# A change to a kernel

A Trainium2 kernel in Tile for eight cores. Each change is traced through the code before it is run; then its result is given, and at the end why.

## The inputs

From the reference program:

~~~python
D_MODEL = 1024
BATCH = 1
SEQ = 1024
DEPTH = 2
N_A_LAYERS = DEPTH // 2
N_B_LAYERS = DEPTH - N_A_LAYERS
M_EXPAND = 2
M_D_INNER = M_EXPAND * D_MODEL
M_HEADDIM = 64
M_HEADS = M_D_INNER // M_HEADDIM
M_GROUPS = 4
M_D_STATE = 128
M_D_CONV = 4
M_CHUNK = 128
M_CONV_DIM = M_D_INNER + 2 * M_GROUPS * M_D_STATE
M_IN_DIM = 2 * M_D_INNER + 2 * M_GROUPS * M_D_STATE + M_HEADS
SB_HEAD_DIM = 64
SB_HEADS = D_MODEL // SB_HEAD_DIM
SB_WIDTH = SB_HEADS * SB_HEAD_DIM
SB_BLOCK = 128
EPS = 1e-6
kernel_name = 'yoco_mamba2_stickbreaking_adaln'
_drawn_inputs = setup_float32
def setup_float32(seed: int = 0) -> dict:
    key = jax.random.key(0)
    ks = jax.random.split(key, 24)
    f32 = jnp.float32
    def nrm(k, shape, fan_in, mult=1.0):
        return jax.random.normal(k, shape, f32) * (mult * fan_in ** -0.5)
    def gain(k, shape):
        return 1.0 + 0.05 * jax.random.normal(k, shape, f32)
    def small(k, shape):
        return 0.01 * jax.random.normal(k, shape, f32)
    x = jax.random.normal(ks[0], (BATCH, SEQ, D_MODEL), f32)
    c = jax.random.normal(ks[1], (BATCH, D_MODEL), f32)
    ada_w = nrm(ks[2], (DEPTH, D_MODEL, 3 * D_MODEL), D_MODEL, 0.5)
    ada_b = small(ks[3], (DEPTH, 3 * D_MODEL))
    norm_g = gain(ks[4], (DEPTH, D_MODEL))
    m_in_w = nrm(ks[5], (N_A_LAYERS, D_MODEL, M_IN_DIM), D_MODEL)
    m_conv_w = nrm(ks[6], (N_A_LAYERS, M_D_CONV, M_CONV_DIM), M_D_CONV)
    m_conv_b = small(ks[7], (N_A_LAYERS, M_CONV_DIM))
    dt0 = jnp.exp(jax.random.uniform(ks[8], (N_A_LAYERS, M_HEADS), f32,
                                     np.log(1e-3).astype(np.float32), np.log(1e-1).astype(np.float32)))
    m_dt_bias = dt0 + jnp.log(-jnp.expm1(-dt0))
    m_a_log = jnp.log(jax.random.uniform(ks[9], (N_A_LAYERS, M_HEADS), f32, 1.0, 16.0))
    m_d = 1.0 + 0.1 * jax.random.normal(ks[10], (N_A_LAYERS, M_HEADS), f32)
    m_norm_g = gain(ks[11], (N_A_LAYERS, M_D_INNER))
    m_out_w = nrm(ks[12], (N_A_LAYERS, M_D_INNER, D_MODEL), M_D_INNER)
    kv_ada_w = nrm(ks[13], (D_MODEL, 2 * D_MODEL), D_MODEL, 0.5)
    kv_ada_b = small(ks[14], (2 * D_MODEL,))
    kv_norm_g = gain(ks[15], (D_MODEL,))
    kv_w = nrm(ks[16], (D_MODEL, 2 * SB_WIDTH), D_MODEL)
    sb_in_w = nrm(ks[17], (N_B_LAYERS, D_MODEL, 2 * SB_WIDTH), D_MODEL)
    sb_out_w = nrm(ks[18], (N_B_LAYERS, SB_WIDTH, D_MODEL), SB_WIDTH)
    final_g = gain(ks[19], (D_MODEL,))
    return {'x': x, 'c': c, 'ada_w': ada_w, 'ada_b': ada_b, 'norm_g': norm_g,
            'm_in_w': m_in_w, 'm_conv_w': m_conv_w, 'm_conv_b': m_conv_b,
            'm_dt_bias': m_dt_bias, 'm_a_log': m_a_log, 'm_d': m_d,
            'm_norm_g': m_norm_g, 'm_out_w': m_out_w,
            'kv_ada_w': kv_ada_w, 'kv_ada_b': kv_ada_b, 'kv_norm_g': kv_norm_g, 'kv_w': kv_w,
            'sb_in_w': sb_in_w, 'sb_out_w': sb_out_w, 'final_g': final_g}
def setup_float32(seed=0):
    import zlib
    import numpy as np
    out = dict(_drawn_inputs(seed))
    spreads = {}
    factors = {'ada_b': 4.536,
     'm_conv_b': 8.0,
     'm_d': 2.99,
     'm_norm_g': 3.998,
     'kv_ada_b': 8.0,
     'kv_norm_g': 7.829}
    for name, (base, spread) in spreads.items():
        noise = np.random.default_rng([zlib.crc32(name.encode()), seed]).standard_normal(out[name].shape)
        drawn = base * np.exp(spread * noise) if base else spread * noise
        out[name] = __import__('jax').numpy.asarray(drawn.astype(out[name].dtype))
    for name, factor in factors.items():
        out[name] = (out[name] * factor).astype(out[name].dtype)
    return out
def setup_inputs():
    return {k: jnp.asarray(v).astype(jnp.bfloat16) for k, v in setup_float32(0).items()}
~~~

## The kernel

This version passes the check below.

~~~python
import itertools
from contextlib import ExitStack
import concourse.bass as bass
from concourse import mybir
from concourse.libnrt import PhysicalAddress
from concourse.replica_groups import get_dma_mask_from_physical, logical_to_physical_core_id
BF = mybir.dt.bfloat16
F32 = mybir.dt.float32
F16 = mybir.dt.float16
ACT = mybir.ActivationFunctionType
ALU = mybir.AluOpType
GROUPS = [list(range(8))]
EPS = 1e-6
NLE = "natural_log_exp_and_others"
SILU = "silu_and_others"
SPLUS = "softplus"
def input_shard_spec():
    eight = ("core_a", "core_b", "hbm")
    return {
        "c": (None, eight),
        "ada_w": (None, eight, None),
        "kv_ada_w": (eight, None),
    }
def kernel(tc, ins, outs):
    with tc.manual_schedule(engines={mybir.EngineType.Activation}):
        body(tc, ins, outs)
def interleave(*gens):
    live = [[g, n] for g, n in gens]
    while live:
        for item in list(live):
            for _ in range(item[1]):
                try:
                    next(item[0])
                except StopIteration:
                    live.remove(item)
                    break
def run(g):
    for _ in g:
        pass
def body(tc, ins, outs):
    nc = tc.nc
    out = outs[0]
    pid = nc.partition_id()
    grp = pid // 2
    V, S, P, T = nc.vector, nc.scalar, nc.gpsimd, nc.tensor
    es = ExitStack()
    with es:
        cst = es.enter_context(tc.sbuf_pool(name="cst", bufs=1))
        ps = es.enter_context(tc.psum_pool(name="ps", bufs=1))
        esa = ExitStack()
        pa = esa.enter_context(tc.sbuf_pool(name="pa", bufs=1))
        def psum(shape, dt=F32, tag="mm"):
            return ps.tile(shape, dt, tag=tag, bufs={"mm": 3, "pac": 2, "aux": 1, "tr": 2}[tag], name=tag)
        def sb(shape, dt=BF, name=None, pool=None):
            return (pool or cst).tile(shape, dt, name=name)
        def tt(o, a, b, op, eng=None):
            return (eng or V).tensor_tensor(out=o, in0=a, in1=b, op=op)
        def act(o, i, f, **kw):
            return S.activation(out=o, in_=i, func=f, **kw)
        def mm(o, l, r, st, sp, **kw):
            return T.matmul(o, l, r, start=st, stop=sp, **kw)
        def exchange(dst, src, nm, repeat=None, rearrange=None):
            with tc.collective(replica_groups=GROUPS, shared_outs=[dst], sems=1, stream=nm) as cc:
                (s,) = cc.sems
                inc = cc.remote_dma_broadcast_einops(dst, src, remote_sem=s, repeat=repeat, rearrange=rearrange)
                cc.wait_inc(s, inc, acquire=[dst])
        def gather_on_rank0(dst, src, nm):
            with tc.collective(replica_groups=GROUPS, shared_outs=[dst], sems=1, stream=nm) as cc:
                (sem,) = cc.sems
                for arm in tc.SwitchCoreId([mybir.EngineType.Pool]):
                    rank = arm.logical % 8
                    phys = [logical_to_physical_core_id(arm.logical - rank + r, arm.node_id_4) for r in range(8)]
                    to = PhysicalAddress.from_phys(phys[0], node_id=arm.node_id_4)
                    masks = [get_dma_mask_from_physical(p, phys[0]) for p in phys]
                    cc.remote_dma(dst[:, rank, :], src, remote_sem=sem, pid=to.pnc, routing_id=to.rid, dma_engine_mask=masks[rank])
                    if rank == 0:
                        cc.wait_inc(sem, sum(bin(m).count("1") for m in masks), acquire=[dst])
        def pair_share(dst, src, nm):
            with tc.collective(replica_groups=GROUPS, shared_outs=[dst], sems=1, stream=nm) as cc:
                (sem,) = cc.sems
                for arm in tc.SwitchCoreId([mybir.EngineType.Pool]):
                    rank = arm.logical % 8
                    phys = [logical_to_physical_core_id(arm.logical - rank + r, arm.node_id_4) for r in range(8)]
                    inc = 0
                    for r in (rank, rank ^ 1):
                        to = PhysicalAddress.from_phys(phys[r], node_id=arm.node_id_4)
                        cc.remote_dma(dst[:, rank % 2, :], src, remote_sem=sem, pid=to.pnc, routing_id=to.rid,
                                      dma_engine_mask=get_dma_mask_from_physical(phys[rank], phys[r]))
                        inc += bin(get_dma_mask_from_physical(phys[r], phys[rank])).count("1")
                    cc.wait_inc(sem, inc, acquire=[dst])
        pe = esa.enter_context(tc.sbuf_pool(name="pe", bufs=1))
        ccol = sb([128, 1], BF, "ccol")
        xnat = sb([128, 1024], BF, "xnat", pe)
        adaA = sb([128, 2048], BF, "adaA", pe)
        adaB = sb([128, 6144], BF, "adaB", pa)
        prm = [sb([64, 128], BF, f"prm{i}", pe) for i in range(2)]
        S.dma_start(out=ccol[:], in_=ins["c"].rearrange("a p -> p a"))
        nc.sync.dma_start(out=adaA[:], in_=ins["ada_w"][0, :, 0:2048])
        for q in range(2):
            nc.sync.dma_start(out=xnat[64 * q:64 * q + 64, :], in_=ins["x"][0][bass.ds(pid * 64 + 512 * q, 64), :])
        nc.sync.dma_start(out=prm[0][0:48, :], in_=ins["ada_b"].rearrange("l (a p) -> (l a) p", p=128))
        nc.sync.dma_start(out=prm[0][48:64, :], in_=ins["norm_g"].rearrange("l (a p) -> (l a) p", p=128))
        cwr = ins["m_conv_w"][0]
        bc0 = grp * 128 + (pid % 2) * 512
        conv_cols = [pid * 256, pid * 256 + 128, bc0 + 2048]
        rows = [
            (0, ins["kv_ada_b"].rearrange("(a p) -> a p", p=128), 16),
            (16, ins["kv_norm_g"].rearrange("(a p) -> a p", p=128), 8),
            (24, ins["m_norm_g"].rearrange("l (a p) -> (l a) p", p=128), 16),
            (40, ins["final_g"].rearrange("(a p) -> a p", p=128), 8),
        ] + [(48 + 4 * i, cwr[:, bass.ds(c0, 128)], 4) for i, c0 in enumerate(conv_cols)]
        mw = ins["m_in_w"][0].rearrange("(k p) n -> p k n", p=128)
        wBCD = pa.tile([128, 8, 132], BF, name="wBCD")
        wX = pa.tile([128, 8, 256], BF, name="wX")
        wZ = pa.tile([128, 8, 256], BF, name="wZ")
        nc.sync.dma_start(out=wBCD[:, :, 0:128], in_=mw[:, :, bass.ds(bc0 + 4096, 128)])
        for r0, src, n in rows:
            nc.sync.dma_start(out=prm[1][r0:r0 + n, :], in_=src)
        nc.sync.dma_start(out=wBCD[:, :, 128:132], in_=mw[:, :, bass.ds(pid * 4 + 5120, 4)])
        cb = sb([128, 3], BF, "cb")
        nc.sync.dma_start(out=cb[:, 0:2], in_=ins["m_conv_b"][0][bass.ds(pid * 256, 256)].rearrange("(c p) -> p c", p=128))
        nc.sync.dma_start(out=cb[:, 2:3], in_=ins["m_conv_b"][:, bass.ds(bc0 + 2048, 128)].rearrange("a p -> p a"))
        hp3 = sb([128, 3, 4], BF, "hp3")
        for i, n in enumerate(["m_dt_bias", "m_a_log", "m_d"]):
            nc.sync.dma_start(out=hp3[:, i, :], in_=ins[n][0:1, bass.ds(pid * 4, 4)].broadcast_to([128, 4]))
        load_late = lambda: (
            nc.sync.dma_start(out=wX[:], in_=mw[:, :, bass.ds(pid * 256 + 2048, 256)]),
        )
        dtb, alog, dsk = hp3[:, 0, :], hp3[:, 1, :], hp3[:, 2, :]
        ident = sb([128, 128], BF, "ident")
        ones = sb([128, 128], BF, "ones")
        nones = sb([128, 128], F16, "nones")
        smask = sb([128, 128], BF, "smask")
        o1024 = sb([128, 128], BF, "o1024")
        o512 = sb([128, 128], BF, "o512")
        triU = sb([128, 128], BF, "triU")
        ntriI = sb([128, 128], F16, "ntriI")
        epsc = sb([128, 1], F32, "epsc")
        V.memset(ones[:], 1.0)
        V.memset(nones[:], -1.0)
        V.memset(o1024[:], 1.0 / 1024)
        V.memset(o512[:], 1.0 / 512)
        V.memset(epsc[:], EPS)
        P.affine_select(out=ident[:], in_=ones[:], pattern=[[1, 128]], compare_op=ALU.is_equal, fill=0.0, base=0, channel_multiplier=-1)
        P.affine_select(out=triU[:], in_=ones[:], pattern=[[1, 128]], compare_op=ALU.is_ge, fill=0.0, base=0, channel_multiplier=-1)
        ntriU = sb([128, 128], BF, "ntriU")
        P.affine_select(out=ntriU[:], in_=nones[:], pattern=[[1, 128]], compare_op=ALU.is_ge, fill=0.0, base=0, channel_multiplier=-1)
        P.affine_select(out=ntriI[:], in_=nones[:], pattern=[[-1, 128]], compare_op=ALU.is_ge, fill=0.0, base=0, channel_multiplier=1)
        P.memset(smask[:], 0.0)
        P.affine_select(out=smask[:], in_=smask[:], pattern=[[1, 128]], compare_op=ALU.is_gt, fill=-1e30, base=0, channel_multiplier=-1)
        nmask = sb([128, 4, 128], BF, "nmask")
        P.memset(nmask[:], 0.0)
        P.affine_select(out=nmask[:], in_=nmask[:], pattern=[[0, 4], [1, 128]], compare_op=ALU.is_ge, fill=-1e30, base=0, channel_multiplier=-1)
        S.preload_act_table_set(SILU)
        cact = sb([128, 1], BF, "cact")
        act(cact[:], ccol[:], ACT.Silu)
        S.preload_act_table_set(NLE)
        vec = sb([128, 64], F32, "vec")
        pcol = sb([128, 128], F32, "pcol")
        recs = {}
        def ada_part(src, lo, n, nm):
            pt = psum([128, n], F32, "pac")
            for i in range(n):
                mm(pt[:, i:i + 1], src[:, i * 128:(i + 1) * 128], cact[:], True, True)
            part = sb([128, n], F32, "part" + nm)
            V.tensor_copy(out=part[:], in_=pt[:])
            rec = recs[nm] = sb([128, 8, n], F32, "rec" + nm)
            exchange(rec[:], part[:], "ada" + nm, repeat="R p f -> S p R f")
            if nm == "a":
                V.tensor_copy(out=wX[0:1, 0, 0:1], in_=part[0:1, 0:1])
                load_late()
            V.tensor_reduce(out=vec[:, lo:lo + n], in_=rec[:].rearrange("p r f -> p f r"), axis=mybir.AxisListType.X, op=ALU.add)
            tt(vec[:, lo:lo + n], vec[:, lo:lo + n], pcol[:, lo:lo + n], ALU.add)
        def warm(n, src):
            pw = psum([128, 512], tag="pac")
            for _ in range(n):
                mm(pw[:], ident[:], src, True, True)
        def mk_gs(scale_lo, g_lo, nm):
            t = sb([128, 8], F32, "gs" + nm)
            V.scalar_tensor_tensor(out=t[:], in0=vec[:, scale_lo:scale_lo + 8], scalar=1.0, in1=pcol[:, g_lo:g_lo + 8], op0=ALU.add, op1=ALU.mult)
            return t
        xT = sb([128, 2, 8, 64], BF, "xT")
        px = psum([128, 8, 128], BF, "aux")
        for j in range(8):
            T.transpose(px[:, j, :], xnat[:, j * 128:(j + 1) * 128], ident[:])
        for q in range(2):
            V.tensor_copy(out=xT[:, q], in_=px[:, :, 64 * q:64 * q + 64])
        def norm_T(src, pool, nm):
            sq = pool.tile([128, 8, 64], BF, name="sq" + nm)
            tt(sq[:], src, src, ALU.mult)
            pm = psum([128, 64], F32, "aux")
            for j in range(8):
                mm(pm[:], o1024[:], sq[:, j, :], j == 0, j == 7)
            r = pool.tile([128, 64], F32, name="r" + nm)
            act(r[:], pm[:], ACT.Ln, bias=epsc[:])
            act(r[:], r[:], ACT.Exp, scale=-0.5)
            return r
        def bc8(r):
            return r[:].unsqueeze(1).broadcast_to([128, 8, 64])
        def gather_T(src, dst, nm):
            for j in range(0, 8, 4):
                exchange(dst[j // 4][:], src[:, j:j + 4, :], f"g{nm}{j}", repeat="R p j t -> S p j R t")
        hA = [[cst.tile([128, 4, 8, 64], BF, name=f"hA{q}{i}") for i in range(2)] for q in range(2)]
        xn = [sb([128, 8, 64], BF, f"xn{q}") for q in range(2)]
        pp = psum([128, 2, 64], BF, "tr")
        T.transpose(pp[:, 0, :], prm[0][:], ident[0:64, 0:64])
        V.tensor_copy(out=pcol[:, 0:48], in_=pp[:, 0, 0:48])
        V.tensor_copy(out=pcol[:, 64:80], in_=pp[:, 0, 48:64])
        for q in range(2):
            r = norm_T(xT[:, q], cst, f"x{q}")
            tt(xn[q][:], xT[:, q], bc8(r), ALU.mult)
        with tc.high_priority():
            ada_part(adaA, 0, 16, "a")
            gsA = mk_gs(8, 64, "A")
            for q in range(2):
                for j in range(8):
                    if j % 2:
                        act(xn[q][:, j, :], xn[q][:, j, :], ACT.Identity, scale=gsA[:, j:j + 1], bias=vec[:, j:j + 1])
                    else:
                        V.tensor_scalar(out=xn[q][:, j, :], in0=xn[q][:, j, :], scalar1=gsA[:, j:j + 1], scalar2=vec[:, j:j + 1], op0=ALU.mult, op1=ALU.add)
                gather_T(xn[q], hA[q], f"x{q}")
        warm(5, xn[0][:].rearrange("p j t -> p (j t)"))
        V.tensor_copy(out=wZ[0:1, 0, 0:1], in_=xn[1][0:1, 7, 0:1])
        nc.sync.dma_start(out=wZ[:], in_=mw[:, :, bass.ds(pid * 256, 256)])
        pp2 = psum([128, 64], BF, "tr")
        T.transpose(pp2[:, 0:60], prm[1][0:60], ident[0:60, 0:60])
        V.tensor_copy(out=pcol[:, 48:64], in_=pp2[:, 0:16])
        V.tensor_copy(out=pcol[:, 80:124], in_=pp2[:, 16:60])
        cwf = pcol[:, 112:124].rearrange("p (i j) -> p i j", i=3)
        def cols(h, k, t0, n):
            return h[k // 4][:, k % 4, t0 // 64:(t0 + n) // 64, :].rearrange("p a t -> p (a t)")
        def gated(t, ap):
            P.tensor_copy(out=t[0:1, 0, 0:1], in_=ap)
        wO = pa.tile([128, 16, 1024], BF, name="wO")
        wK = sb([128, 8, 128], BF, "wK")
        wV = sb([128, 8, 128], BF, "wV")
        wQ = sb([128, 8, 128], BF, "wQ")
        wG = sb([128, 8, 128], BF, "wG")
        wF = sb([128, 8, 1024], BF, "wF")
        kvw = ins["kv_w"].rearrange("(k p) n -> p k n", p=128)
        sbw = ins["sb_in_w"][0].rearrange("(k p) n -> p k n", p=128)
        adaB6 = adaB[:].rearrange("p (a b) -> p a b", a=6)
        def mk_shift(lo, nm):
            t = sb([128, 8], BF, "sh" + nm)
            V.tensor_copy(out=t[:], in_=vec[:, lo:lo + 8])
            return t
        def scaled(w, gs):
            for k in range(8):
                V.tensor_scalar(out=w[:, k, :], in0=w[:, k, :], scalar1=gs[:, k:k + 1], scalar2=None, op0=ALU.mult)
        def col_bias(pt, w, c0, sh):
            for k in range(8):
                mm(pt, w[:, k, c0:c0 + 128], sh[:, k:k + 1], k == 0, k == 7)
        def row_bias(pt, w, c0, n, sh):
            for k in range(8):
                mm(pt, sh[:, k:k + 1].broadcast_to([128, 128]), w[:, k, c0:c0 + n], k == 0, k == 7)
        dbias = sb([128, 4], F32, "dbias")
        V.tensor_copy(out=dbias[:], in_=dtb)
        aneg = sb([128, 4], F32, "aneg")
        act(aneg[:], alog, ACT.Exp)
        V.tensor_scalar(out=aneg[:], in0=aneg[:], scalar1=-1.0, scalar2=None, op0=ALU.mult)
        diagD = sb([128, 2, 128], BF, "diagD")
        for ct in range(2):
            tt(diagD[:, ct, :].rearrange("p (e f) -> p e f", e=2), ident[:].rearrange("p (e f) -> p e f", e=2),
               dsk[:, 2 * ct:2 * ct + 2].unsqueeze(2).broadcast_to([128, 2, 64]), ALU.mult, eng=P)
        cdiag = sb([128, 2, 4, 128], BF, "cdiag")
        for c in (0, 1):
            tt(cdiag[:, c], ident[:].unsqueeze(1).broadcast_to([128, 4, 128]),
               cwf[:, c, :].unsqueeze(2).broadcast_to([128, 4, 128]), ALU.mult, eng=P)
        mng = sb([128, 16], BF, "mng")
        V.tensor_copy(out=mng[:], in_=pcol[:, 88:104])
        cbf = sb([128, 3], F32, "cbf")
        V.tensor_copy(out=cbf[:], in_=cb[:])
        tmp = esa.enter_context(tc.sbuf_pool(name="tmp", bufs=2, reuse_waits="tile"))
        dt = sb([128, 8, 4], F32, "dt")
        am = sb([128, 8, 4], BF, "am")
        acn = sb([128, 8, 4], F32, "acn")
        wend = sb([128, 8, 4], F32, "wend")
        dec = sb([128, 8, 4], F32, "dec")
        eac = sb([128, 8, 4], F32, "eac")
        def dt_stage(q):
            b = [128, 4, 4]
            cs = slice(4 * q, 4 * q + 4)
            pdt = psum(b, F32, "aux")
            for c in range(4):
                for k in range(8):
                    mm(pdt[:, c, :], cols(hA[q], k, c * 128, 128), wBCD[:, k, 128:132], k == 0, k == 7)
            raw = tmp.tile(b, F32, name="raw")
            tt(raw[:], pdt[:], dbias[:].unsqueeze(1).broadcast_to(b), ALU.add)
            yield
            ax = tmp.tile(b, F32, name="ax")
            act(ax[:], raw[:], ACT.Abs)
            act(ax[:], ax[:], ACT.Exp, scale=-1.0)
            act(ax[:], ax[:], ACT.Ln, bias=1.0)
            yield
            V.scalar_tensor_tensor(out=dt[:, cs], in0=raw[:], scalar=0.0, in1=ax[:], op0=ALU.max, op1=ALU.add)
            tt(am[:, cs], dt[:, cs], aneg[:].unsqueeze(1).broadcast_to(b), ALU.mult)
            pac = psum([128, 2, 4, 4], F32, "aux")
            mm(pac[:, 0], triU[:], am[:, cs], True, True)
            mm(pac[:, 1], ones[:], am[:, cs], True, True)
            V.tensor_scalar(out=acn[:, cs], in0=pac[:, 0], scalar1=-1.0, scalar2=None, op0=ALU.mult)
            tt(wend[:, cs], pac[:, 1], acn[:, cs], ALU.add)
            yield
            act(wend[:, cs], wend[:, cs], ACT.Exp)
            act(dec[:, cs], pac[:, 1], ACT.Exp)
            act(eac[:, cs], acn[:, cs], ACT.Exp, scale=-1.0)
        u = [pa.tile([128, 1028], BF, name=f"u{i}") for i in range(3)]
        for i in range(3):
            V.memset(u[i][:, 0:3], 0.0)
        xbc = [pa.tile([128, 1024], BF, name=f"xbc{i}") for i in range(3)]
        bc = [pa.tile([128, 2, 512], BF, name=f"bc{q}") for q in range(2)]
        sz = pa.tile([128, 8, 256], BF, name="sz")
        wsel = {0: (wX, 0), 1: (wX, 128), 2: (wBCD, 0)}
        conv_pe = {(1, 0), (1, 1)}
        accs = {}
        def inproj_xbc(q, order=(2, 0, 1)):
            for i in order:
                w, c0 = wsel[i]
                pt = psum([128, 512])
                for k in range(8):
                    mm(pt[:], w[:, k, c0:c0 + 128], cols(hA[q], k, 0, 512), k == 0, k == 7)
                o = 3 + 512 * q
                S.copy(u[i][:, o:o + 512], pt[:])
                if (q, i) not in conv_pe:
                    if q:
                        acc = adaB[:, 1024 * (i - 2):1024 * (i - 1)].bitcast(F32)
                    else:
                        acc = tmp.tile([128, 512], F32, name=f"acc{i}", bufs=1)[:]
                    b = 512 * q
                    V.tensor_scalar(out=acc, in0=u[i][:, b:b + 512], scalar1=cwf[:, i, 0:1], scalar2=cbf[:, i:i + 1], op0=ALU.mult, op1=ALU.add)
                    for j in range(1, 4):
                        V.scalar_tensor_tensor(out=acc, in0=u[i][:, b + j:b + j + 512], scalar=cwf[:, i, j:j + 1], in1=acc, op0=ALU.mult, op1=ALU.add)
                    accs[q, i] = acc
                yield
        def silu_xbc(q):
            hs = slice(512 * q, 512 * q + 512)
            for i in (2, 0, 1):
                if (q, i) in conv_pe:
                    pt = psum([128, 512], tag="pac")
                    for j in range(4):
                        mm(pt[:], cdiag[:, i, j, :], u[i][:, 512 * q + j:512 * q + j + 512], j == 0, j == 3)
                    act(xbc[i][:, hs], pt[:], ACT.Silu, bias=cbf[:, i:i + 1])
                else:
                    act(xbc[i][:, hs], accs[q, i], ACT.Silu)
                if i == 2:
                    pair_share(bc[q][:], xbc[i][:, hs], f"bc{q}")
        def z_stage(q):
            for c in range(4):
                pt = psum([128, 256])
                for k in range(8):
                    mm(pt[:], cols(hA[q], k, c * 128, 128), wZ[:, k, :], k == 0, k == 7)
                act(sz[:, 4 * q + c, :], pt[:], ACT.Silu)
        b4 = [128, 4, 128]
        yT = [pa.tile([128, 8, 2, 64], BF, name=f"yT{q}") for q in range(2)]
        state = [None, None]
        sd = {}
        def ssd_a(c):
            ts = slice(c * 128, c * 128 + 128)
            BT, CT = (bc[c // 4][:, i, c % 4 * 128:c % 4 * 128 + 128] for i in range(2))
            pac2 = psum(b4, tag="pac")
            for h in range(4):
                mm(pac2[:, h, :], am[:, c, h:h + 1].broadcast_to([128, 128]), triU[:], h == 0, False, skip_group_check=True)
            mm(pac2[:], ntriU[:], am[:, c, :].unsqueeze(2).broadcast_to(b4), False, False, skip_group_check=True)
            mm(pac2[:], ident[:], nmask[:], False, True, skip_group_check=True)
            psc = psum([128, 128], F32, "aux")
            mm(psc[:], BT, CT, True, True)
            ptr = psum([128, 3, 128], BF, "tr")
            T.transpose(ptr[:, 0, :], xbc[0][:, ts], ident[:])
            T.transpose(ptr[:, 1, :], xbc[1][:, ts], ident[:])
            T.transpose(ptr[:, 2, :], BT, ident[:])
            L = tmp.tile(b4, BF, name="L", bufs=3)
            act(L[:], pac2[:], ACT.Exp)
            sc = tmp.tile([128, 128], BF, name="sc", bufs=3)
            S.copy(sc[:], psc[:])
            xdt = tmp.tile([128, 4, 64], BF, name="xdt", bufs=4)
            tt(xdt[:], ptr[:, 0:2, :].rearrange("p a (b c) -> p (a b) c", b=2), dt[:, c, :].unsqueeze(2).broadcast_to([128, 4, 64]), ALU.mult)
            Bn = xw = None
            if c < 7:
                Bn = tmp.tile([128, 128], BF, name="Bn", bufs=3)
                S.copy(Bn[:], ptr[:, 2, :])
                xw = tmp.tile([128, 4, 64], BF, name="xw", bufs=3)
                tt(xw[:], xdt[:], wend[:, c, :].unsqueeze(2).broadcast_to([128, 4, 64]), ALU.mult, eng=P)
            sd[c] = [L, sc, xdt, Bn, xw]
        def ssd_b(c):
            L, sc, xdt, Bn, xw = sd[c]
            ts = slice(c * 128, c * 128 + 128)
            st = state[0]
            pso = psum([128, 2, 4, 64])
            if c < 7:
                mm(pso[:, 0], Bn[:], xw[:], True, c == 0, skip_group_check=True)
                if c > 0:
                    mm(pso[:, 0], ident[:], state[1][:], False, True, skip_group_check=True)
            if c > 0:
                mm(pso[:, 1], bc[c // 4][:, 1, c % 4 * 128:c % 4 * 128 + 128], st[:], True, True, skip_group_check=True)
            if c < 7:
                st2 = tmp.tile([128, 4, 64], BF, name="st", bufs=2)
                S.copy(st2[:], pso[:, 0])
                if c < 6:
                    sdc = tmp.tile([128, 4, 64], BF, name="sdc")
                    tt(sdc[:], st2[:], dec[:, c + 1, :].unsqueeze(2).broadcast_to([128, 4, 64]), ALU.mult)
                    state[1] = sdc
                state[0] = st2
            yo = None
            if c > 0:
                yo = tmp.tile([128, 4, 64], BF, name="yo")
                tt(yo[:], pso[:, 1], eac[:, c, :].unsqueeze(2).broadcast_to([128, 4, 64]), ALU.mult)
            M = tmp.tile(b4, BF, name="M")
            tt(M[:], L[:], sc[:].unsqueeze(1).broadcast_to(b4), ALU.mult)
            sd[c] = [M, xdt, yo]
        def ssd_c(c):
            M, xdt, yo = sd[c]
            ts = slice(c * 128, c * 128 + 128)
            py = psum([128, 4, 64])
            if c > 0:
                mm(py[:], ident[:], yo[:], True, False, skip_group_check=True)
            for ct in range(2):
                mm(py[:, 2 * ct:2 * ct + 2, :], xbc[ct][:, ts], diagD[:, ct, :], c == 0 and ct == 0, False, skip_group_check=True)
            for h in range(4):
                mm(py[:, h, :], M[:, h, :], xdt[:, h, :], False, h == 3, skip_group_check=True)
            yn = tmp.tile([128, 256], BF, name="yn")
            tt(yn[:], py[:].rearrange("p a b -> p (a b)"), sz[:, c, :], ALU.mult)
            sd[c] = yn
        def ssd_d(c):
            yn = sd.pop(c)
            q, cc = c // 4, c % 4
            pty = psum([128, 2, 128], BF, "tr")
            for ct in range(2):
                T.transpose(pty[:, ct, :], yn[:, ct * 128:(ct + 1) * 128], ident[:])
            S.copy(yT[q][:, 2 * cc:2 * cc + 2].rearrange("p s a t -> p a s t"), pty[:].rearrange("p a (s t) -> p a s t", s=2))
        def ssd():
            ssd_a(0)
            ssd_a(1)
            ssd_b(0)
            for c in range(8):
                if c < 7:
                    ssd_b(c + 1)
                yield
                if c < 6:
                    ssd_a(c + 2)
                yield
                ssd_c(c)
                if c > 0:
                    ssd_d(c - 1)
                yield
            ssd_d(7)
        yall = [sb([128, 8, 2, 64], BF, f"yall{q}") for q in range(2)]
        x1T = [sb([128, 8, 64], F32, f"x1T{q}") for q in range(2)]
        hB = hA
        rowx = []
        def row_stage(q):
            exchange(yall[q][:], yT[q][:], f"y{q}", rearrange="R p S a t -> S p R a t")
            yield
            ya = yall[q][:].rearrange("p (g e) a t -> p g (e a) t", g=4)
            sq = tmp.tile([128, 4, 4, 64], BF, name="ysq")
            tt(sq[:], ya, ya, ALU.mult)
            yb = tmp.tile([128, 4, 4, 64], BF, name="yb")
            tt(yb[:], ya, mng[:].rearrange("p (g e) -> p g e", g=4).unsqueeze(3).broadcast_to([128, 4, 4, 64]), ALU.mult)
            pm = psum([128, 4, 64], F32, "aux")
            for a in range(4):
                mm(pm[:], o512[:], sq[:, :, a, :], a == 0, a == 3)
            if q == 0:
                warm(5, sq[:, 0:2].rearrange("p g e t -> p (g e t)"))
            r = tmp.tile([128, 4, 64], F32, name="yr")
            act(r[:], pm[:], ACT.Ln, bias=epsc[:])
            rb = tmp.tile([128, 4, 64], BF, name="yrb")
            act(rb[:], r[:], ACT.Exp, scale=-0.5)
            tt(yb[:], yb[:], rb[:].unsqueeze(2).broadcast_to([128, 4, 4, 64]), ALU.mult)
            yield
            pos = [psum([128, 4, 64], tag="tr" if q else "mm") for _ in range(2)]
            for d in range(8):
                po = pos[d // 4][:, d % 4, :]
                for k in range(16):
                    mm(po, wO[:, k, d * 128:(d + 1) * 128], yb[:, k // 4, k % 4, :], k == 0, k == 15)
                if d % 2:
                    yield
            if q == 1:
                warm(6, rowx[0])
            for i, po in enumerate(pos):
                n = 4
                ds = slice(n * i, n * i + n)
                t = tmp.tile([128, n, 64], F32, name="x1m")
                tt(t[:], po[:], vec[:, 16 + n * i:16 + n * i + n].unsqueeze(2).broadcast_to([128, n, 64]), ALU.mult)
                tt(x1T[q][:, ds, :], t[:], xT[:, q, ds, :], ALU.add)
            yield
            r = norm_T(x1T[q][:], tmp, "y")
            xn = tmp.tile([128, 8, 64], BF, name="xn1")
            tt(xn[:], x1T[q][:], bc8(r), ALU.mult)
            rowx.append(xn[:].rearrange("p j t -> p (j t)"))
            gather_T(xn, hB[q], f"y{q}")
            yield
        def layer2_weights():
            gsK = mk_gs(56, 80, "K")
            shK = mk_shift(48, "K")
            gsQ = mk_gs(32, 72, "Q")
            shQ = mk_shift(24, "Q")
            pb2 = psum([128, 3], F32, "tr")
            for i, (w, sh) in enumerate([(wK, shK), (wQ, shQ), (wG, shQ)]):
                col_bias(pb2[:, i:i + 1], w, 0, sh)
            V.tensor_copy(out=kqb[:], in_=pb2[:])
            pvb = psum([128, 128], F32, "tr")
            row_bias(pvb[:], wV, 0, 128, shK)
            V.tensor_copy(out=vbias[:], in_=pvb[:])
            for w, gs in ((wK, gsK), (wQ, gsQ), (wV, gsK), (wG, gsQ)):
                scaled(w, gs)
            yield
        L2 = {"K": wK, "Q": wQ, "V": wV, "G": wG}
        kqb = sb([128, 3], F32, "kqb")
        vbias = sb([128, 128], F32, "vbias")
        kT = sb([128, 2, 1024], BF, "kT")
        for h in range(2):
            P.memset(kT[64 - 64 * h:128 - 64 * h, h, :], 0.0)
        qT = sb([128, 1024], BF, "qT")
        sg = sb([128, 1024], BF, "sg")
        vn = sb([128, 8, 128], BF, "vn")
        def kq_stage(q):
            for nm in "KQ":
                pt = psum([128, 512], tag="pac")
                for k in range(8):
                    mm(pt[:], L2[nm][:, k, :], cols(hB[q], k, 0, 512), k == 0, k == 7)
                hs = slice(q * 512, q * 512 + 512)
                if nm == "K":
                    for h in range(2):
                        hp = slice(64 * h, 64 * h + 64)
                        V.tensor_scalar(out=kT[hp, h, hs], in0=pt[hp], scalar1=kqb[hp, 0:1], scalar2=None, op0=ALU.add)
                else:
                    V.tensor_scalar(out=qT[:, hs], in0=pt[:], scalar1=kqb[:, 1:2], scalar2=0.125, op0=ALU.add, op1=ALU.mult)
                yield
        def g_stage(q):
            pt = psum([128, 512], tag="pac")
            for k in range(8):
                mm(pt[:], L2["G"][:, k, :], cols(hB[q], k, 0, 512), k == 0, k == 7)
            V.tensor_scalar(out=graw[:, q * 512:q * 512 + 512], in0=pt[:], scalar1=kqb[:, 2:3], scalar2=None, op0=ALU.add)
        def g_silu(q):
            hs = slice(q * 512, q * 512 + 512)
            e = at.tile([128, 512], F32, name="ge", bufs=2)
            V.tensor_scalar(out=e[:], in0=graw[:, hs], scalar1=-1.0, scalar2=80.0, op0=ALU.mult, op1=ALU.min)
            act(e[:], e[:], ACT.Exp)
            act(e[:], e[:], ACT.Ln, bias=1.0)
            act(e[:], e[:], ACT.Exp, scale=-1.0)
            tt(sg[:, hs], e[:], graw[:, hs], ALU.mult)
        def v_stage(q):
            for c in range(4):
                pt = psum([128, 128], tag="tr")
                for k in range(8):
                    mm(pt[:], cols(hB[q], k, c * 128, 128), L2["V"][:, k, :], k == 0, k == 7)
                tt(vn[:, 4 * q + c, :], pt[:], vbias[:], ALU.add)
                yield
        sp, SS = {}, {}
        def rng(q, i):
            return max(0, i * 128 - 512 * q)
        def logits(q, i, st_only):
            c0 = rng(q, i)
            pts = []
            for h in range(2):
                pt = psum([128, 512], tag="mm" if st_only else next(banks))
                mm(pt[:, 0:512 - c0], kT[:, h, i * 128:i * 128 + 128], qT[:, 512 * q + c0:512 * q + 512], True, st_only, skip_group_check=True)
                pts.append(pt)
            return pts
        def sp_stage(q, at):
            for i in range(4 * q + 3, -1, -1):
                n = 512 - rng(q, i)
                for h, pt in enumerate(logits(q, i, True)):
                    key = (q, h, i)
                    sp[key] = at.tile([128, n], F16, name=f"sp{q}{h}{i}")
                    act(sp[key][:], pt[:, 0:n], ACT.Softplus)
                    if i >= 4 * q:
                        P.affine_select(out=sp[key][:, 0:128], in_=sp[key][:, 0:128], pattern=[[1, 128]], compare_op=ALU.is_gt, fill=0.0, base=0, channel_multiplier=-1)
                    if i == 4 * q + 3:
                        continue
                    up = (q, h, i + 1)
                    if i == 4 * q + 2:
                        SS[key] = sp[up]
                        continue
                    w1 = 512 - rng(q, i + 1)
                    w2 = SS[up].shape[1]
                    t = at.tile([128, w1], F16, name=f"ss{q}{h}{i}")
                    if w1 > w2:
                        V.tensor_copy(out=t[:, 0:w1 - w2], in_=sp[up][:, 0:w1 - w2])
                    tt(t[:, w1 - w2:], sp[up][:, w1 - w2:], SS[up][:], ALU.add)
                    SS[key] = t
                yield
        og = [sb([128, 8, 64], BF, f"og{q}") for q in range(2)]
        banks = itertools.cycle(["mm", "tr", "mm", "tr", "mm", "aux"])
        def exp_stage(q, at):
            po = [psum([128, 512], F32, "pac"), psum([128, 512], F32, "pac")]
            last = 4 * q + 3
            aa = {}
            def pv(lo, hi):
                for i in range(lo, hi):
                    c0 = rng(q, i)
                    for h in range(2):
                        hp = slice(64 * h, 64 * h + 64)
                        mm(po[h][hp, c0:512], vn[:, i, hp], aa[i, h][:, 0:512 - c0], i == 0, i == last, skip_group_check=True)
            for i in range(last + 1):
                c0 = rng(q, i)
                n = 512 - c0
                for h, pt in enumerate(logits(q, i, False)):
                    key = (q, h, i)
                    a = aa[i, h] = at.tile([128, n], BF, name=f"a{q}{h}{i}")
                    w = SS[key].shape[1] if i < last else 0
                    if i >= 4 * q:
                        mm(pt[:, 0:128], ident[:], smask[:], False, False, skip_group_check=True)
                    mm(pt[:, 0:n], ntriI[:], sp[key][:], False, not w, skip_group_check=True)
                    if w:
                        mm(pt[:, n - w:n], nones[:], SS[key][:], False, True, skip_group_check=True)
                    act(a[:, 0:n], pt[:, 0:n], ACT.Exp)
                if i == 6:
                    pv(0, 4)
                yield
            pv(4 * q, last + 1)
            for h in range(2):
                hp = slice(64 * h, 64 * h + 64)
                tt(og[q][hp].rearrange("p s t -> p (s t)"), po[h][hp, :], sg[hp, q * 512:q * 512 + 512], ALU.mult)
        outr = out[0].rearrange("(q r t) f -> q t r f", q=2, r=8)
        def final_stage(q, at):
            oall = at.tile([128, 8, 64], BF, name=f"oall{q}")
            exchange(oall[:], og[q][:], f"o{q}", rearrange="R p S t -> S p R t")
            yield
            x2 = at.tile([128, 8, 64], BF, name=f"x2{q}")
            pos = [psum([128, 8 // (q + 1), 64]) for _ in range(q + 1)]
            for d in range(8):
                po = pos[d * (q + 1) // 8][:, d % (8 // (q + 1)), :]
                for k in range(8):
                    mm(po, wF[:, k, d * 128:(d + 1) * 128], oall[:, k, :], k == 0, k == 7)
            yield
            ptf = psum([64, 8, 128], BF, "tr")
            for i, po in enumerate(pos):
                n = 8 // (q + 1)
                ds = slice(n * i, n * i + n)
                t = at.tile([128, n, 64], F32, name=f"x2m{q}{i}")
                tt(t[:], po[:], vec[:, 40 + n * i:40 + n * i + n].unsqueeze(2).broadcast_to([128, n, 64]), ALU.mult)
                tt(x2[:, ds, :], t[:], x1T[q][:, ds, :], ALU.add)
                for d in range(n * i, n * i + n):
                    T.transpose(ptf[:, d, :], x2[:, d, :], ident[:])
            yield
            sq = at.tile([64, 1024], BF, name=f"sq{q}")
            ss = at.tile([64, 1], F32, name=f"ssq{q}")
            flat = ptf[:].rearrange("p a b -> p (a b)")
            act(sq[:], flat, ACT.Square, accum_out=ss[:])
            act(ss[:], ss[:], ACT.Ln, scale=1.0 / 1024, bias=epsc[0:64])
            act(ss[:], ss[:], ACT.Exp, scale=-0.5)
            ob = at.tile([64, 1024], BF, name=f"ob{q}")
            for e in range(2):
                hs = slice(512 * e, 512 * e + 512)
                V.scalar_tensor_tensor(out=ob[:, hs], in0=flat[:, hs], scalar=ss[:], in1=fgB[:, hs], op0=ALU.mult, op1=ALU.mult)
            for e in range(2):
                hs = slice(512 * e, 512 * e + 512)
                gather_on_rank0(fin[q][:, e], ob[:, hs], f"f{q}{e}")
                nc.sync.dma_start(out=outr[q][:, :, hs], in_=fin[q][:, e])
            yield
        def later_loads():
            ready = hA[1][1][0:1, 0, 0, 0:1]
            for i in (0, 1, 4):
                gated(adaB6[:, i:i + 1, :], ready)
            nc.sync.dma_start(out=adaB[:, 0:1024], in_=ins["ada_w"][0, :, 2048:3072])
            nc.sync.dma_start(out=adaB[:, 1024:4096], in_=ins["ada_w"][1])
            nc.sync.dma_start(out=adaB[:, 4096:6144], in_=ins["kv_ada_w"][:])
            for t, src in [
                (wK, kvw[:, :, bass.ds(pid * 128, 128)]),
                (wV, kvw[:, :, bass.ds(pid * 128 + 1024, 128)]),
                (wQ, sbw[:, :, bass.ds(pid * 128, 128)]),
                (wG, sbw[:, :, bass.ds(pid * 128 + 1024, 128)]),
                (wO, ins["m_out_w"][0].rearrange("(k p) n -> p k n", p=128)),
                (wF, ins["sb_out_w"][0].rearrange("(k p) n -> p k n", p=128)),
            ]:
                if t is wO:
                    ada_part(adaB, 16, 48, "b")
                if t is wK:
                    gated(t, adaB[0:1, 4096:4097])
                elif t is wO:
                    gated(t, recs["b"][0:1, 0, 0:1])
                elif t is wF:
                    gated(t, recs["b"][0:1, 0, 0:1])
                else:
                    gated(t, adaB[0:1, 4096:4097])
                nc.sync.dma_start(out=t[:], in_=src)
        def steps(g, n):
            for _ in range(n):
                next(g, None)
        in0 = inproj_xbc(0)
        steps(in0, 2)
        run(dt_stage(0))
        run(in0)
        later_loads()
        in1 = inproj_xbc(1)
        d1 = dt_stage(1)
        steps(in1, 1)
        with tc.high_priority():
            steps(d1, 1)
        steps(in1, 1)
        with tc.high_priority():
            steps(d1, 2)
        run(in1)
        run(d1)
        S.preload_act_table_set(SILU)
        for q in range(2):
            silu_xbc(q)
            z_stage(q)
            if q == 0:
                run(layer2_weights())
        S.preload_act_table_set(NLE)
        g, r0, r1 = ssd(), row_stage(0), row_stage(1)
        steps(g, 15)
        steps(r0, 1)
        run(g)
        steps(r1, 1)
        steps(r0, 1)
        steps(r0, 1)
        steps(r1, 1)
        run(r0)
        run(r1)
        run(kq_stage(0))
        esa.close()
        at = es.enter_context(tc.sbuf_pool(name="at", bufs=1, reuse_waits="tile"))
        fin = [at.tile([64, 2, 8, 512], BF, name=f"fin{q}") for q in range(2)]
        graw = at.tile([128, 1024], F32, name="graw")
        fgB = at.tile([64, 1024], BF, name="fgB")
        nc.sync.dma_start(out=fgB[:], in_=ins["final_g"][:].unsqueeze(0).broadcast_to([64, 1024]))
        for q in range(2):
            P.tensor_copy(out=fin[q][0:1, 0, 0, 0:1], in_=hA[1][1][0:1, 0, 0, 0:1])
            nc.sync.dma_start(out=fin[q][:].rearrange("t e r f -> t e (r f)").rearrange("t e (r f) -> t e r f", f=1024), in_=ins["sb_out_w"][0][512 * q:512 * q + 512, :].rearrange("(t e r) f -> t e r f", e=2, r=4))
        S.preload_act_table_set(SPLUS)
        run(sp_stage(0, at))
        run(kq_stage(1))
        run(sp_stage(1, at))
        for q in range(2):
            run(v_stage(q))
            g_stage(q)
        S.preload_act_table_set(NLE)
        x0, x1, f0, f1 = exp_stage(0, at), exp_stage(1, at), final_stage(0, at), final_stage(1, at)
        steps(x0, 2)
        g_silu(0)
        run(x0)
        steps(f0, 1)
        steps(x1, 2)
        g_silu(1)
        run(x1)
        steps(f1, 1)
        steps(f0, 2)
        steps(f1, 1)
        run(f0)
        run(f1)
~~~

## The check

Each version is built for the chip and then run in the instruction-level simulator with its race detector on. The run must end, and the outputs must be finite and agree with the reference within bounds. A version can fail by a data race, a semaphore race, a deadlock, NaN or inf, wrong values, a read of memory that it has not written, or a refusal by the build. The simulator fills memory that was never written with NaN and refuses most reads of bytes that still belong to an earlier tile. Tile gives a tile its slot at its first write; tiles of one tag take their slots in the order in which the code first writes them, while other ready work may be reordered; a deadlock over slots is found when the kernel is built. The race detector takes semaphore waits and drains, with what follows from them, as order. Queue order serves between TensorE's matmuls and transposes, except in the row-tile case below; on another engine it does not order a compute instruction's write after an earlier compute instruction's read, whatever the distance. It also counts as data races, when nothing orders them, two engines on one PSUM bank and 32-partition quadrant, reads included; two matmuls from different row tiles of one tiling mode into one bank and quadrant; and two Pool instructions in which different Q7 cores both read or both write the same 16 partitions, the cores being counted from each operand's start partition. A wait on an engine's compute instruction covers its earlier compute instructions. Most reads of SBUF or PSUM bytes last written under another tensor's name are refused, padding included.

## Change 1, to the kernel above

~~~diff
--- before.py
+++ after.py
@@ -647,31 +647,28 @@
                 gather_on_rank0(fin[q][:, e], ob[:, hs], f"f{q}{e}")
                 nc.sync.dma_start(out=outr[q][:, :, hs], in_=fin[q][:, e])
             yield
-        def later_loads():
+        def ada_loads():
             ready = hA[1][1][0:1, 0, 0, 0:1]
             for i in (0, 1, 4):
                 gated(adaB6[:, i:i + 1, :], ready)
             nc.sync.dma_start(out=adaB[:, 0:1024], in_=ins["ada_w"][0, :, 2048:3072])
             nc.sync.dma_start(out=adaB[:, 1024:4096], in_=ins["ada_w"][1])
             nc.sync.dma_start(out=adaB[:, 4096:6144], in_=ins["kv_ada_w"][:])
+        def layer2_loads():
             for t, src in [
                 (wK, kvw[:, :, bass.ds(pid * 128, 128)]),
                 (wV, kvw[:, :, bass.ds(pid * 128 + 1024, 128)]),
                 (wQ, sbw[:, :, bass.ds(pid * 128, 128)]),
                 (wG, sbw[:, :, bass.ds(pid * 128 + 1024, 128)]),
+            ]:
+                gated(t, adaB[0:1, 4096:4097])
+                nc.sync.dma_start(out=t[:], in_=src)
+        def out_loads():
+            for t, src in [
                 (wO, ins["m_out_w"][0].rearrange("(k p) n -> p k n", p=128)),
                 (wF, ins["sb_out_w"][0].rearrange("(k p) n -> p k n", p=128)),
             ]:
-                if t is wO:
-                    ada_part(adaB, 16, 48, "b")
-                if t is wK:
-                    gated(t, adaB[0:1, 4096:4097])
-                elif t is wO:
-                    gated(t, recs["b"][0:1, 0, 0:1])
-                elif t is wF:
-                    gated(t, recs["b"][0:1, 0, 0:1])
-                else:
-                    gated(t, adaB[0:1, 4096:4097])
+                gated(t, bc[1][0:1, 0, 0:1])
                 nc.sync.dma_start(out=t[:], in_=src)
         def steps(g, n):
             for _ in range(n):
@@ -680,10 +677,12 @@
         steps(in0, 2)
         run(dt_stage(0))
         run(in0)
-        later_loads()
+        ada_loads()
         in1 = inproj_xbc(1)
         d1 = dt_stage(1)
         steps(in1, 1)
+        layer2_loads()
+        ada_part(adaB, 16, 48, "b")
         with tc.high_priority():
             steps(d1, 1)
         steps(in1, 1)
@@ -697,6 +696,7 @@
             z_stage(q)
             if q == 0:
                 run(layer2_weights())
+        out_loads()
         S.preload_act_table_set(NLE)
         g, r0, r1 = ssd(), row_stage(0), row_stage(1)
         steps(g, 15)
~~~

### Trace

1. The diff in order.
   - `later_loads` becomes `ada_loads`: the gates on `adaB6` slabs 0, 1, 4 and three DMAs into `adaB` (columns 0:1024, 1024:4096, 4096:6144).
   - New `layer2_loads`: wK, wV, wQ, wG, each gated on `adaB[0:1, 4096:4097]`.
   - New `out_loads`: wO and wF, now gated on `bc[1][0:1, 0, 0:1]` in place of `recs["b"]`.
   - The call of `ada_part(adaB, 16, 48, "b")` leaves the load function. It now stands after `steps(in1, 1)` (tag `pac`, tiles `partb` and `recb`, stream `adab`, vec columns 16:64).
   - `out_loads()` is called after the silu/z loop, before the NLE preload.

2. The new gate of `out_loads`. `gated` is a Pool `tensor_copy` from `bc[1]` into one bf16 element of wO or wF, both in SBUF, so Pool may do it. Who writes `bc[1][0:1, 0, 0:1]`? `pair_share(bc[q][:], xbc[i][:, hs], f"bc{q}")` at q = 1, i = 2. It sends slot `rank % 2` to the core and its partner, so slots 0 and 1 are both filled, and it ends in `cc.wait_inc(sem, inc, acquire=[dst])`. `silu_xbc(1)` runs in the loop above the new call, so the bytes exist under the name `bc1`. The DMA then overwrites the whole of wO or wF, and the gated element is a write that Tile orders before it.

3. The consumers of wO and wF. wO is first read in `row_stage` after its second yield, and wF in `final_stage`. Both come after `out_loads()` in program order, so the reads depend on the DMAs. Closed.

4. `layer2_loads`. The gate reads `adaB[0:1, 4096:4097]`, which is filled by the kv DMA into 4096:6144. wK, wV, wQ and wG are first used in `layer2_weights` at q = 0 of the silu loop, after the loads. That function needs vec columns 24:32, 32:40, 48:56 and 56:64, which `ada_part` "b" still writes earlier in the program. The order of definitions holds.

5. PSUM for the moved `ada_part`. `psum([128, 48], F32, "pac")` is 192 bytes per partition, so one bank, and the tag has 2 buffers. Earlier `pac` tiles are those of ada "a" and `warm(5, ...)`, each with all its users already written. Later ones come in `silu_xbc`. `dt_stage` uses the tag `aux`. No slot cycle appears: the `pac` tile is released by the copy into `partb`, which waits only for the matmuls.

6. The moved reads of `adaB`. `ada_part` runs `mm(pt[:, i:i + 1], src[:, i * 128:(i + 1) * 128], cact[:], True, True)` for i = 0 to 47. Trip 0 reads columns 0:128, trip 7 reads 896:1024, trip 24 reads 3072:3200, trip 47 reads 6016:6144. Does anything else write these columns between the DMAs and this new place?

7. `steps(in1, 1)` now precedes it. The first trip of `inproj_xbc(1)` has i = 2, from `order=(2, 0, 1)`. `conv_pe = {(1, 0), (1, 1)}` does not hold (1, 2), so the branch is entered with q = 1: `acc = adaB[:, 1024 * (i - 2):1024 * (i - 1)].bitcast(F32)`. That is `adaB[:, 0:1024]` seen as 512 fp32 values per partition. One `V.tensor_scalar` writes all 512, and three `V.scalar_tensor_tensor` update them. All four stand before the yield, so before `ada_part`.

8. In the earlier text `ada_part` ran inside `later_loads()`, before `inproj_xbc(1)` was stepped, so its matmuls read the weights and the convolution had to wait for them. Now the relation is reversed. Could the scheduler still place the matmuls first? Tile records the dependency of a read on the earlier overlapping write in program order; the write-then-read edge forces the matmuls of trips 0 to 7 behind the convolution. `tc.high_priority()` is not around either one and removes no edge. The first write also waits for the DMA into 0:1024, so the weights land and are then overwritten. There is no race: the order is fixed and gives the wrong contents.

9. What trips 0 to 7 read. Each fp32 word supplies two bf16 numbers: the upper half near the convolution value, the lower half made of the low 16 mantissa bits. Column parity decides, so 64 of each 128 output rows take lower halves. Such a half is Inf or NaN when its bits 14 to 7 are all ones. The fp32 sums hold products of two bf16 values (up to 16 significant bits) at differing exponents, so those bits are well filled: about 1 in 256. Each lower-half output sums 128 of them, so roughly 0.4 of the 512 such outputs meet a non-finite element, some 200 of them. Other halves have exponents near the top of the range.

10. The path onward. `partb` columns 0:8 go through `exchange` into `recb`, and `V.tensor_reduce` adds over eight ranks into vec columns 16:24, which makes non-finite entries more common still. `row_stage` multiplies `po` by `vec[:, 16 + n * i:...]` and adds xT to make `x1T`. `norm_T` sums squares over the features of each token, so NaN reaches whole tokens, then k, q and v, and the output.

11. The other user of the region, `act(xbc[i][:, hs], accs[q, i], ACT.Silu)` at (1, 2), still reads a proper `acc`, since nothing reloads columns 0:1024. Trips 8 to 47 read 1024:6144, which `acc` does not touch. Those parts are right, and only the layer 0 gate is spoiled.

12. Weighing: the wO/wF gate and the L2 loads close. The overwrite of `adaB[:, 0:1024]` before its use is certain on every schedule. Every byte was written under `adaB`, so no refusal of the read is expected. Finite wrong values would require the low halves to avoid an all-ones exponent in 65536 elements, which is not credible. NaN or Inf in vec 16:24 and then in the outputs is forecast.

Verdict before the run: it produces NaN or inf (chance of passing: 3 in 100).

### Result

The version produced NaN or inf.

~~~text
concourse.bass_interp.WorkerFailure: Worker process crashed during simulation: 1 (exit code 1), 2 (exit code 1), 3 (exit code 1), 4 (exit code 1), 5 (exit code 1), 6 (exit code 1), 7 (exit code 1), 8 (exit code 1)
Worker 1 raised bass_rust.NonfiniteError: the PE array's copy of I-492's weights has 20 nan elements, 0.1220703125%
(The other workers' errors are in this exception's `raised`, and on stderr.)
~~~

## Trying a fix

Steps 6 to 9 hold: the fp32 `acc` of (1, 2) overwrites `adaB[:, 0:1024]` before `ada_part` loads it as weights. The 20 NaN elements are 0.1220703125% of one 128 × 128 load; I-492 is likely one of its trips 0 to 7. The accumulator needs other storage.

~~~diff
--- before.py
+++ after.py
@@ -323,5 +323,5 @@
                 if (q, i) not in conv_pe:
                     if q:
-                        acc = adaB[:, 1024 * (i - 2):1024 * (i - 1)].bitcast(F32)
+                        acc = wO[:, 0, :].bitcast(F32)
                     else:
                         acc = tmp.tile([128, 512], F32, name=f"acc{i}", bufs=1)[:]
~~~

Slab 0 of `wO` holds 1024 bf16, exactly 512 fp32, and adds no space. Only (1, 2) takes this branch, and `silu_xbc(1)` reads it before `out_loads()` in program order, so the gate and the full DMA wait for that read. `adaB` then keeps its weights. The remaining risks are the bitcast of the three-dimensional tile's slice and a fault in the moved loads that the NaN hid; neither looks likely. Chance of passing: 88 in 100.

The patched version passed the check.

The run confirms that separate storage for the sum removes the NaN and that the moved calls and loads pass with it; the patched version was not run on a chip. The patch cures the fault and keeps the whole change. It ties the load of `wO` to the read of `acc`, which the gate on `bc[1]` already follows, since the core's own send comes after that read. A later move of `out_loads()` ahead of `silu_xbc(1)` would reopen the question.

## Why change 1 failed

The deciding rule is program order in the code: Tile makes a later read depend on the earlier overlapping write, so it preserves whichever order the text gives. Before the change, `ada_part` ran inside `later_loads()`, ahead of `inproj_xbc(1)`, and the convolution reused columns whose weights had already been read.

On a chip the same ordered overwrite would replace the layer 0 gate weights by convolution bits, so the output would be wrong there too (not run).

The trace in hindsight. The forecast was right. Step 7 decided it, finding the write to columns 0:1024 before `ada_part`, and step 8 fixed the order; both hold. Recounted: 48 trips of 128 columns make 6144; 8 × 64 = 512 low-half outputs; 1 − (255/256)^128 is about 0.39, so about 202 of them; 128 × 512 = 65536 words.

Step 9's "about 1 in 256" was an estimate: it predicts about 32 non-finite values among a block's 8192 low halves, and the message counts NaN elements alone, fewer than that. The result settles that non-finite weights occur. Step 10's path to the output was not run, because the simulator stopped at the weight load. The patched version passed with the moved calls and loads in place, in line with steps 2 to 5.

To carry over. When a call that reads a buffer is moved past other code, look for a view of that buffer, such as a `bitcast` scratch slice, that the passed code writes, and compare its columns with those the moved call still reads.
